# A change to a kernel

A Trainium2 kernel in Tile for eight cores. Each change is traced through the code before it is run; then its result is given, and at the end why.

## The inputs

From the reference program:

~~~python
D_MODEL = 1024
BATCH = 1
SEQ = 256
DEPTH = 2
N_HEADS = 16
N_KV_HEADS = 4
HEAD_DIM = D_MODEL // N_HEADS
KV_GROUP = N_HEADS // N_KV_HEADS
QKV_DIM = (N_HEADS + 2 * N_KV_HEADS) * HEAD_DIM
SCALE = HEAD_DIM ** -0.5
GRID_W = 64
ROPE_THETA = 10000.0
ROPE_AXIS_DIM = HEAD_DIM // 2
Q_BLOCK = 128
WINDOW = 128
N_MIXERS = 2
N_REL_BUCKETS = 32
REL_MAX_DIST = 128
N_GROUPS = 4
EXPERTS_PER_GROUP = 4
N_EXPERTS = N_GROUPS * EXPERTS_PER_GROUP
TOP_K_IN_GROUP = 2
D_EXPERT = D_MODEL // 2
NORM_EPS = 1e-6
NEG_INF = -1e30
kernel_name = 'hybrid_axial_window_gqa_hier_moe_encoder'
_drawn_inputs = setup_float32
def setup_float32(seed: int = 0) -> dict:
    key = jax.random.key(0)
    ks = jax.random.split(key, 16)
    f32 = jnp.float32
    nrm = lambda k, shape, scale: jax.random.normal(k, shape, f32) * scale
    return {
        'x': nrm(ks[0], (BATCH, SEQ, D_MODEL), 1.0),
        'ln_mix': 1.0 + nrm(ks[1], (DEPTH, D_MODEL), 0.02),
        'w_qkv': nrm(ks[2], (DEPTH, D_MODEL, QKV_DIM), D_MODEL ** -0.5),
        'q_norm': 1.0 + nrm(ks[3], (DEPTH, HEAD_DIM), 0.02),
        'k_norm': 1.0 + nrm(ks[4], (DEPTH, HEAD_DIM), 0.02),
        'w_o': nrm(ks[5], (DEPTH, N_HEADS * HEAD_DIM, D_MODEL), (N_HEADS * HEAD_DIM) ** -0.5),
        'rel_bias': nrm(ks[6], (N_HEADS, N_REL_BUCKETS), 0.5),
        'sinks': nrm(ks[7], (DEPTH // N_MIXERS, N_HEADS), 0.5),
        'ln_ffn': 1.0 + nrm(ks[8], (DEPTH, D_MODEL), 0.02),
        'w_group': nrm(ks[9], (DEPTH, D_MODEL, N_GROUPS), D_MODEL ** -0.5),
        'w_expert': nrm(ks[10], (DEPTH, D_MODEL, N_EXPERTS), D_MODEL ** -0.5),
        'w1': nrm(ks[11], (DEPTH, N_EXPERTS, D_MODEL, D_EXPERT), D_MODEL ** -0.5),
        'w3': nrm(ks[12], (DEPTH, N_EXPERTS, D_MODEL, D_EXPERT), D_MODEL ** -0.5),
        'w2': nrm(ks[13], (DEPTH, N_EXPERTS, D_EXPERT, D_MODEL), D_EXPERT ** -0.5),
    }
def setup_float32(seed=0):
    import zlib
    import numpy as np
    out = dict(_drawn_inputs(seed))
    spreads = {}
    factors = {'ln_mix': 8.0, 'q_norm': 3.485, 'k_norm': 8.0, 'sinks': 8.0}
    for name, (base, spread) in spreads.items():
        noise = np.random.default_rng([zlib.crc32(name.encode()), seed]).standard_normal(out[name].shape)
        drawn = base * np.exp(spread * noise) if base else spread * noise
        out[name] = __import__('jax').numpy.asarray(drawn.astype(out[name].dtype))
    for name, factor in factors.items():
        out[name] = (out[name] * factor).astype(out[name].dtype)
    return out
def setup_inputs():
    return {k: jnp.asarray(v).astype(jnp.bfloat16) for k, v in setup_float32(0).items()}
~~~

## The kernel

This version passes the check below. Parts that the changes do not touch are left out, as marked.

~~~python
import math
import numpy as np
import ml_dtypes
import concourse.bass as bass
from concourse import mybir
F32 = mybir.dt.float32
F16 = mybir.dt.float16
BF = mybir.dt.bfloat16
ACT = mybir.ActivationFunctionType
ALU = mybir.AluOpType
AX = mybir.AxisListType
GROUPS = [list(range(8))]
W_START, W_QKV, W_QKV2, W_NORM, W_NORM2, W_SOFT, W_WO, W_WO2, W_ROUTE, W_SLOT, W_SUM, W_SUM2 = 5, 1, 5, 1, 1, 6, 2, 1, 6, 3, 4, 5
DEPTH = 4
A_END, B_END = (8, 9), (13, 15)
APART = 2.0**83
C = 64
SHARD8 = ("core_a", "core_b", "hbm")
def input_shard_spec():
    return {
        "x": (None, SHARD8, None),
        "rel_bias": (SHARD8, None),
        "sinks": (None, SHARD8),
        "w1": (None, SHARD8, None, None),
        "w3": (None, SHARD8, None, None),
        "w2": (None, SHARD8, None, None),
    }
def _t5_bucket(rel):
    nb, max_exact = 16, 8
    ret = np.where(rel > 0, nb, 0)
    n = np.abs(rel)
    large = max_exact + (
        np.log(np.maximum(n, 1).astype(np.float32) / np.float32(max_exact))
        / np.float32(math.log(128 / max_exact))
        * np.float32(nb - max_exact)
    ).astype(np.int32)
    large = np.minimum(large, nb - 1)
    return ret + np.where(n < max_exact, n, large)
def _constants():
# ... lines 40 to 44 left out
    rotm[rot, p] = 1.0
    block = (p[:, None] // 64 == p[None, :] // 64).astype(np.float32)
    pos = np.arange(256)
    row, col = pos // 64, pos % 64
    fr = 10000.0 ** (-(np.arange(16, dtype=np.float32) * 2.0 / 32.0))
    ar, ac = row[:, None] * fr[None], col[:, None] * fr[None]
    cos = np.concatenate([np.cos(ar), np.cos(ar), np.cos(ac), np.cos(ac)], 1).astype(np.float32).T
    sin = np.concatenate([-np.sin(ar), np.sin(ar), -np.sin(ac), np.sin(ac)], 1).astype(np.float32).T
# ... lines 53 to 57 left out
    perm[p, 32 * jj + 16 * T + q] = 1.0
    upper = (p[:, None] <= p[None, :]).astype(np.float32)
    iota = np.tile(np.arange(1, C + 1, dtype=np.float32), (128, 1))
    rel = np.arange(512) - 255
    onehot = np.zeros((33, 512), np.float32)
    bk = _t5_bucket(rel)
    for u in range(512):
        if abs(rel[u]) <= 128:
            onehot[bk[u], u] = 1.0
        else:
            onehot[32, u] = 1.0
    bc = np.zeros((128, 128), np.float32)
    bc[0:4] = (p // 32)[None, :] == np.arange(4)[:, None]
    t32 = p % 32
    sel = (t32[:, None] == t32[None, :]).astype(np.float32) / 1024
    b16 = np.concatenate([ident, bc, rotm, block, sel, perm, upper, iota, ident[::-1], perm.T], 1).astype(ml_dtypes.bfloat16)
    return f32, onehot.astype(ml_dtypes.bfloat16), b16
def kernel(tc, ins, outs):
# ... lines 76 to 78 left out
    d_one = nc.inline_tensor(conehot, name="k_one")
    d_b16 = nc.inline_tensor(cb16, name="k_b16")
    d_tv = nc.dram_tensor("tv_scratch", [2, 512], BF)
    ET = mybir.EngineType
    with (
        tc.sbuf_pool(name="w", bufs=1) as wp,
        tc.sbuf_pool(name="k", bufs=1) as kp,
        tc.sbuf_pool(name="x", bufs=1) as xp,
        tc.sbuf_pool(name="s", bufs=1) as sp,
        tc.psum_pool(name="ps", bufs=7) as pp,
        tc.psum_pool(name="wps", bufs=1) as wps,
    ):
        def bank(dt=F32, n=512):
            return pp.tile([128, n], dt, name="bank", tag="bank")
        r_hi = xp.tile([128, 8, 256], BF, name="r_hi")
        r_lo = xp.tile([128, 8, 256], BF, name="r_lo")
        r_ss = xp.tile([1, 8, 32], F32, name="r_ss")
        r_o = xp.tile([128, 8, 32], F16, name="r_o")
        r_h = xp.tile([128, 8, 256], BF, name="r_h")
        r_m = xp.tile([128, 2, 2], F16, name="r_m")
        r_c = xp.tile([128, 2, 2], F32, name="r_c")
        r_y = xp.tile([128, 8, 256], F16, name="r_y")
        r_out = xp.tile([128, 8, 256], BF, name="r_out")
        shared = [b[:] for b in (r_hi, r_lo, r_ss, r_o, r_h, r_m, r_c, r_y, r_out)]
        warm_ps = wps.tile([128, 512], F32, name="warm_ps")
        xin = kp.tile([128, 256], BF, name="xin")
        kb = kp.tile([128, 9 * 128 + C], BF, name="kb")
        gvec = kp.tile([16, 128], BF, name="gvec")
        qvec = kp.tile([4, 128], BF, name="qvec")
        wz = kp.tile([128, 512], BF, name="wz")
        nc.vector.memset(wz[:], 1.0)
        xrow = sp.tile([32, 1024], BF, name="xrow", tag="pt")
        gvec2 = kp.tile([16, 128], BF, name="gvec2")
        pid = nc.sync.partition_id()
        kvh = pid // 2
        nc.scalar.dma_start(out=xrow[:], in_=ins["x"][0])
        nc.scalar.dma_start(out=gvec[:], in_=ins["ln_mix"][:, :].rearrange("i (k c) -> (i k) c", c=128))
        nc.scalar.dma_start(out=kb[:, 0:128], in_=d_b16[:, 0:128])
        nc.vector.memset(qvec[:], 0.0)
        for w, u, nm in ((0, 0, "q_norm"), (0, 1, "q_norm"), (1, 0, "k_norm")):
            nc.gpsimd.dma_start(out=qvec[2 * w : 2 * w + 2, 64 * u : 64 * u + 64], in_=ins[nm][:, :])
        nc.scalar.preload_act_table_set("natural_log_exp_and_others")
        idb, bcb, rotb, blockb = (kb[:, 128 * i : 128 * i + 128] for i in range(4))
        flipb = kb[:, 896 + C : 1024 + C]
        wqkv = wp.tile([128, 8, 256], BF, name="wqkv")
        wo = wp.tile([128, 8, 1024], BF, name="wo")
        w1, w3, w2 = [], [], []
        for i in range(2):
            w1.append(wp.tile([128, 2, 8, 512], BF, name=f"w1{i}"))
            w3.append(wp.tile([128, 2, 8, 512], BF, name=f"w3{i}"))
            w2.append(wp.tile([128, 2, 4, 1024], BF, name=f"w2{i}"))
        def load_qkv(i):
            src = ins["w_qkv"][i].rearrange("(k p) c -> p k c", p=128)
            return [
                (wqkv[:, :, 128:192], src[:, :, bass.ds(kvh * 64 + 1024, 64)]),
                (wqkv[:, :, 192:256], src[:, :, bass.ds(kvh * 64 + 1280, 64)]),
                (wqkv[:, 0:4, 0:128], src[:, 0:4, bass.ds(pid * 128, 128)]),
                (wqkv[:, 4:8, 0:128], src[:, 4:8, bass.ds(pid * 128, 128)]),
            ]
        def load_wo(i):
            src = ins["w_o"][i].rearrange("(k p) c -> p k c", p=128)
            return [(wo[:, k, :], src[:, k, :]) for k in range(8)]
        def load_w13(i):
            ls = []
            for e in range(2):
                for wt, nm in ((w1, "w1"), (w3, "w3")):
                    src = ins[nm][i, e].rearrange("(k p) c -> p k c", p=128)
                    ls += [(wt[i][:, e, k : k + 2, :], src[:, k : k + 2, :]) for k in range(0, 8, 2)]
            return ls
        def load_w2(i):
            ls = []
            for m in (0, 2):
                for n in range(2):
                    for e in range(2):
                        src = ins["w2"][i, e].rearrange("(k p) c -> p k c", p=128)
                        cs = slice(512 * n, 512 * n + 512)
                        ls.append((w2[i][:, e, m : m + 2, cs], src[:, m : m + 2, cs]))
            return ls
        def after(inst, dep, why):
            tc.add_manual_dep(
                inst.ins,
                dep.ins.name,
                mybir.DependencyInfo(mybir.DependencyClass.Sync, mybir.DependencyReason.DATA),
                reason=why,
            )
        in_flight = []
        def stream(pieces, dep=None):
            for out, src in pieces:
                d = nc.sync.dma_start(out=out, in_=src)
                if dep is not None:
                    after(d, dep, "weights behind the exchange")
                    dep = None
                if len(in_flight) >= DEPTH:
                    after(d, in_flight[-DEPTH], "few weight loads in flight")
                in_flight.append(d)
        kf = kp.tile([128, 512], F32, name="kf")
        km = kp.tile([128, 640], F32, name="km")
        kh = kp.tile([128, 4 * 128 + C], F16, name="kh")
        grow = kp.tile([4, 2, 256], BF, name="grow")
        sinkb = kp.tile([1, 2], BF, name="sinkb")
        wrb = kp.tile([128, 2, 8, 20], BF, name="wrb")
        rbt = kp.tile([33, 2], BF, name="rbt")
        oneh = kp.tile([33, 512], BF, name="oneh")
        rot32, block32, sel32 = km[:, 0:128], km[:, 128:256], km[:, 256:384]
        ident32, unperm32 = km[:, 384:512], km[:, 512:640]
        cosT, sinT = kf[:, 0:256], kf[:, 256:512]
        perm16, upper16 = kh[:, 0:128], kh[:, 128:256]
        iota16 = kh[:, 256 : 256 + C]
        ident16, ones16 = kh[:, 256 + C : 384 + C], kh[:, 384 + C : 512 + C]
        eps = kp.tile([128, 1], F32, name="eps")
        ones32 = kp.tile([128, 128], F32, name="ones32")
        onesb = kp.tile([1, 128], BF, name="onesb")
        gT = kp.tile([128, 36], F32, name="gT")
        gln = kp.tile([128, 2, 256], F32, name="gln")
        sink = kp.tile([128, 2], F32, name="sink")
        wr = kp.tile([128, 2, 8, 24], F32, name="wr")
        tvs = kp.tile([2, 512], BF, name="tvs")
        biasm = kp.tile([128, 2, 384], BF, name="biasm")
        nc.vector.memset(eps[:], 1e-6)
        def warm(n, cols=512):
            for _ in range(n):
                nc.tensor.matmul(warm_ps[:, 0:cols], wz[:, 0:128], wz[:, 0:cols], start=True, stop=True)
        def router_loads(i):
            nc.gpsimd.dma_start(out=wrb[:, i, :, 0:4], in_=ins["w_group"][i].rearrange("(k p) g -> p k g", p=128))
            nc.gpsimd.dma_start(out=wrb[:, i, :, 4:20], in_=ins["w_expert"][i].rearrange("(k p) g -> p k g", p=128))
        def router_constants(i):
            g = gT[:, 16 + 8 * i : 24 + 8 * i].unsqueeze(2).to_broadcast([128, 8, 20])
            nc.gpsimd.tensor_mul(wr[:, i, :, 0:20], wrb[:, i], g)
            nc.gpsimd.tensor_scalar(wr[:, i, :, 20:24], wr[:, i, :, 0:4], APART, None, op0=ALU.mult)
        def constant_loads():
            nc.gpsimd.dma_start(out=kf[0:64, :], in_=d_f32[0:64, :])
            nc.gpsimd.tensor_copy(out=km[:, 0:384], in_=kb[:, 256:640])
            for j in range(4):
                nc.gpsimd.dma_start(out=xin[32 * j : 32 * j + 32, :], in_=ins["x"][0, :, 256 * j : 256 * j + 256])
            nc.gpsimd.dma_start(out=kb[:, 640 : 896 + C], in_=d_b16[:, 640 : 896 + C])
            nc.gpsimd.tensor_copy(out=kh[:, 0 : 256 + C], in_=kb[:, 640 : 896 + C])
            nc.gpsimd.tensor_copy(out=ident16, in_=idb)
            nc.gpsimd.dma_start(out=grow[:], in_=ins["ln_ffn"][:, :].rearrange("i (j c) -> j i c", j=4))
            router_loads(0)
        def bias_loads():
            nc.gpsimd.dma_start(out=sinkb[:], in_=ins["sinks"][0:1, :])
            with nc.allow_non_contiguous_dma(reason="small"):
                nc.gpsimd.dma_start(out=rbt[0:32, :], in_=ins["rel_bias"][:, :].rearrange("h b -> b h"))
            nc.gpsimd.dma_start(out=oneh[:], in_=d_one[:, :])
        def ffn_constants():
            gp = bank()
            nc.tensor.matmul(gp[:], bcb[0:4], grow[:].rearrange("j v c -> j (v c)"), start=True, stop=True)
            nc.scalar.copy(gln[:].rearrange("p v c -> p (v c)"), gp[:])
        def bias_constants():
            tvp = bank()
            nc.tensor.matmul(tvp[0:2, :], rbt[:], oneh[:], start=True, stop=True)
            nc.scalar.copy(tvs[:], tvp[0:2, :])
            skp = bank()
            nc.tensor.matmul(skp[:, 0:2], onesb[:], sinkb[:], start=True, stop=True)
            nc.scalar.copy(sink[:], skp[:, 0:2])
            nc.gpsimd.dma_start(out=d_tv[:, :], in_=tvs[:])
        def bias_tiles():
            src = bass.AP(tensor=d_tv[:, :].tensor, offset=0, ap=[[1, 128], [512, 2], [1, 384]])
            nc.gpsimd.dma_start(out=biasm[:], in_=src)
        with (
            tc.collective(replica_groups=GROUPS, shared_outs=shared, sems=20) as cc,
            tc.manual_schedule(engines={ET.PE, ET.Activation, ET.DVE, ET.SP, ET.Pool}),
        ):
            sems = iter(cc.sems)
            def send(out_ap, in_ap, **kw):
                s = next(sems)
                inc = cc.remote_dma_broadcast_einops(out_ap, in_ap, remote_sem=s, **kw)
                cc.wait_inc(s, inc, acquire=[out_ap])
            stream(load_qkv(0)[:3])
            nc.scalar.dma_start(out=gvec2[:], in_=ins["ln_ffn"][:, :].rearrange("i (k c) -> (i k) c", c=128))
            nc.vector.memset(ones32[:], 1.0)
            nc.vector.memset(onesb[:], 1.0)
            nc.vector.memset(rbt[:], -1e30)
            nc.vector.memset(ones16, 1.0)
            xres = xin
            xT = None
            nc.gpsimd.tensor_copy(out=ident32, in_=idb)
            warm(W_START)
            xTp = bank(BF, 1024)
            for k in range(8):
                c0 = 128 * (k % 2) + 32 * (k // 2)
                nc.tensor.transpose(xTp[:, c0 : c0 + 32], xrow[:, 128 * k : 128 * k + 128], idb[0:32, 0:32])
            gTp = bank(BF, 1024)
            nc.tensor.transpose(gTp[:, 0:16], gvec[:], idb[0:16, 0:16])
            nc.scalar.copy(gT[:, 0:16], gTp[:, 0:16])
            def evacuate(n, dst, src):
                if n % 2:
                    nc.scalar.copy(dst, src)
                else:
                    nc.vector.tensor_copy(out=dst, in_=src)
            shp = lambda ap: ap.rearrange("p (b j t) -> p b j t", b=2, j=4)
            flat = lambda ap: ap.rearrange("p b j t -> p (b j t)")
            for L in range(2):
                gmix = (
                    gT[:, 8 * L : 8 * L + 8].rearrange("p (j b) -> p b j", b=2).unsqueeze(3).to_broadcast([128, 2, 4, 32])
                )
                hhi = sp.tile([128, 2, 4, 32], BF, name="hhi")
                hlo = sp.tile([128, 2, 4, 32], BF, name="hlo")
                h32 = sp.tile([128, 2, 4, 32], F32, name="h32")
                if L == 0:
                    xT = sp.tile([128, 2, 4, 32], F32, name="xT", bufs=2)
                    hhi_i = nc.vector.tensor_mul(hhi[:], shp(xTp[:, 0:256]), gmix)
                    stream(load_qkv(0)[3:], hhi_i)
                    nc.sync.dma_start(out=kb[:, 128:640], in_=d_b16[:, 128:640])
                    nc.scalar.copy(flat(xT[:]), xTp[:, 0:256])
                else:
                    x2 = sp.tile([128, 2, 4, 32], F32, name="xT", bufs=2)
                    for T in range(2):
                        ts = slice(16 * T, 16 * T + 16)
                        nc.vector.tensor_add(
                            x2[:, :, :, ts], xT[:, :, :, ts], sT[T][:, 0:128].rearrange("p (b j q) -> p b j q", b=2, j=4)
                        )
                        nc.vector.tensor_mul(hhi[:, :, :, ts], x2[:, :, :, ts], gmix[:, :, :, ts])
                    xT = x2
                send(r_hi[:], flat(hhi[:]), repeat="R p f -> S p R f")
                nc.vector.tensor_mul(h32[:], xT[:], gmix)
                nc.vector.tensor_sub(hlo[:], h32[:], hhi[:])
                send(r_lo[:], flat(hlo[:]), repeat="R p f -> S p R f")
                sqx = sp.tile([128, 8, 32], F32, name="sqx")
                nc.scalar.activation(sqx[:].rearrange("p k t -> p (k t)"), flat(xT[:]), ACT.Square)
                ssp = bank()
                for k in range(8):
                    nc.tensor.matmul(ssp[0:1, 0:32], ones32[:, 0:1], sqx[:, k, :], start=k == 0, stop=k == 7)
                ssr = sp.tile([1, 32], F32, name="ssr")
                nc.scalar.copy(ssr[:], ssp[0:1, 0:32])
                send(r_ss[:], ssr[:], repeat="R p f -> S p R f")
                if L == 0:
                    constant_loads()
                    warm(W_QKV)
                else:
                    bias_tiles()
                    nc.gpsimd.dma_start(out=kb[:, 896 + C : 1152 + C], in_=d_b16[:, 896 + C : 1152 + C])
                    router_loads(1)
                    nc.gpsimd.tensor_copy(out=unperm32, in_=kb[:, 1024 + C : 1152 + C])
                    warm(W_QKV2)
                qp, kvp = bank(), bank()
                first_hi = None
                def project(pi, out, cols, ks=range(8)):
                    part = (r_hi, r_lo)[pi]
                    hv = part[:].rearrange("p r (b j t) -> p b j r t", b=2, j=4)
                    first = None
                    for k in ks:
                        mm = nc.tensor.matmul(
                            out[:, 0:256], wqkv[:, k, cols], hv[:, k % 2, k // 2], start=pi == 0 and k == 0, stop=pi == 1 and k == 7
                        )
                        first = first or mm
                    return first
                qcols, kvcols = slice(0, 128), slice(128, 256)
                first_hi = project(0, kvp, kvcols)
                project(0, qp, qcols)
                if L == 0:
                    nc.tensor.transpose(gTp[:, 16:32], gvec2[:], idb[0:16, 0:16])
                    nc.tensor.transpose(gTp[:, 32:36], qvec[:], idb[0:4, 0:4])
                    nc.scalar.copy(gT[:, 16:36], gTp[:, 16:36])
                    nc.vector.tensor_scalar_mul(gT[:, 32:34], gT[:, 32:34], 0.125)
                if L == 0:
                    stream(load_wo(0) + load_w13(0)[: A_END[0]], first_hi)
                else:
                    stream(load_wo(1) + load_w13(1)[: A_END[1]], first_hi)
                if L == 0:
                    nc.scalar.copy(kf[64:128, :], kf[0:64, :])
                er = sp.tile([1, 256], F32, name="er")
                erh = sp.tile([1, 256], BF, name="erh")
                erl = sp.tile([1, 256], BF, name="erl")
                ssf = r_ss[:].rearrange("p r t -> p (r t)")
                nc.vector.tensor_scalar(er[:], ssf, 1e-6 / 16, 64e-12, op0=ALU.mult, op1=ALU.add)
                nc.vector.tensor_copy(out=erh[:], in_=er[:])
                nc.vector.tensor_sub(erl[:], er[:], erh[:])
                s2q, s2k, rvp = bank(), bank(), bank()
                rv = sp.tile([128, 2], F32, name="rv")
                tl = lambda nm, p: sp.tile([128, 256], F32, name=nm, bufs=2)[p, :]
                class Norm:
                    def __init__(self, b):
                        self.p = p = (slice(0, 128), slice(0, 64))[b]
                        self.raw, self.s2 = (qp, kvp)[b][p, 0:256], (s2q, s2k)[b][p, 0:256]
                        self.g = gT[p, 32 + 2 * b + L : 33 + 2 * b + L]
                    def eps(self):
                        nc.tensor.matmul(self.s2, onesb[:, self.p], erh[:], start=True, stop=False)
                        nc.tensor.matmul(self.s2, onesb[:, self.p], erl[:], start=False, stop=False)
                    def square(self):
                        p = self.p
                        self.sq = tl("sq", p)
                        nc.scalar.activation(self.sq, self.raw, ACT.Square)
                        if L == 0:
                            self.t2 = tl("t2", p)
                            nc.vector.scalar_tensor_tensor(self.t2, self.raw, self.g, sinT[p, :], op0=ALU.mult, op1=ALU.mult)
                            if p.stop == 64:
                                self.cosine()
                    def cosine(self):
                        p = self.p
                        self.t1 = tl("t1", p)
                        nc.vector.scalar_tensor_tensor(self.t1, self.raw, self.g, cosT[p, :], op0=ALU.mult, op1=ALU.mult)
                    def sums(self):
                        p = self.p
                        nc.tensor.matmul(self.s2, block32[p, p], self.sq, start=False, stop=True)
                        self.ln = tl("ln", p)
                        nc.scalar.activation(self.ln, self.s2, ACT.Ln, scale=1.0 / 64)
                    def inverse(self):
                        self.rn = tl("rn", self.p)
                        nc.scalar.activation(self.rn, self.ln, ACT.Exp, scale=-0.5)
                    def rope(self):
                        if L == 0:
                            p = self.p
                            self.ro = bank()[p, 0:256]
                            nc.tensor.matmul(self.ro, rot32[p, p], self.t2, start=True, stop=True)
                    def rotate(self):
                        self.u = tl("u", self.p)
                        nc.vector.tensor_add(self.u, self.t1, self.ro)
                    def write(self, dst):
                        if L == 0:
                            nc.vector.tensor_mul(dst, self.u, self.rn)
                        else:
                            nc.vector.scalar_tensor_tensor(dst, self.raw, self.g, self.rn, op0=ALU.mult, op1=ALU.mult)
                qn, kn = Norm(0), Norm(1)
                qt = sp.tile([128, 256], F32, name="qt")
                kt = sp.tile([128, 256], F32, name="kt")
                vs = sp.tile([128, 256], F32, name="vs")
                vt = sp.tile([128, 2, 64], F16, name="vt")
                project(1, kvp, kvcols)
                kn.square()
                nc.vector.tensor_copy(out=vs[64:128, :], in_=kvp[64:128, 0:256])
                project(1, qp, qcols, range(5))
                kn.eps()
                qn.eps()
                project(1, qp, qcols, range(5, 8))
                qn.square()
                kn.sums()
                kn.inverse()
# ... lines 407 to 414 left out
                kn.write(kt[0:64, :])
                nc.scalar.copy(kt[64:128, :], kt[0:64, :])
                if L == 0:
                    qn.rotate()
                qn.write(qt[:])
                sc = [bank() for _ in range(4)]
                if L == 1:
                    for hd in range(2):
                        for i in range(2):
                            nc.tensor.matmul(
                                sc[2 * hd + i][:, 0:256], flipb, biasm[:, hd, 128 * (1 - i) : 128 * (1 - i) + 256],
                                start=True, stop=False, skip_group_check=True,
                            )
                for i in range(2):
                    nc.tensor.matmul(
                        rvp[:, 256 + i : 257 + i], ssf[:, 128 * i : 128 * i + 128], sel32[0:1, 0:1], start=True, stop=True
                    )
                    nc.tensor.transpose(
                        rvp[:, 384 + 64 * i : 448 + 64 * i], vs[64:128, 128 * i : 128 * i + 128], ident32[64:128, 64:128]
                    )
                nc.scalar.activation(rv[:], rvp[:, 256:258], ACT.Ln, bias=eps[:])
                nc.scalar.activation(rv[:], rv[:], ACT.Exp, scale=-0.5)
                for i in range(2):
                    nc.scalar.activation(vt[:, i, :], rvp[:, 384 + 64 * i : 448 + 64 * i], ACT.Copy, scale=rv[:, i : i + 1])
                warm(W_NORM if L == 0 else W_NORM2)
                for i in range(2):
                    for hd in range(2):
                        nc.tensor.matmul(
# ... lines 443 to 445 left out
                            start=L == 0,
                            stop=True,
                            skip_group_check=L == 1,
                        )
                nm = sp.tile([128, 4], F32, name="nm")
                es = sp.tile([128, 4], F32, name="es")
                den = sp.tile([128, 4], F32, name="den")
                pe = sp.tile([128, 4, 256], F16, name="pe")
                dg = sp.tile([128, 4, 128], F16, name="dg")
                pt = sp.tile([128, 2, 2, 2, 128], F16, name="pt")
                ot = sp.tile([128, 8, 32], F16, name="ot")
                ptps = [bank(), bank()]
                op = bank()
                warm(W_SOFT)
                for n in range(4):
                    nc.vector.tensor_reduce(nm[:, n : n + 1], sc[n][:, 0:256], axis=AX.X, op=ALU.max, negate=L == 0)
                    if L == 1 and n != 2:
                        ns = slice(2 if n == 3 else n, n + 1)
                        nc.vector.tensor_scalar(
                            nm[:, ns], nm[:, ns], sink[:, n // 2 : n // 2 + 1], -1.0, op0=ALU.max, op1=ALU.mult
                        )
                if L == 1:
                    nc.vector.tensor_add(
                        es[:].rearrange("p (h i) -> p h i", h=2),
                        nm[:].rearrange("p (h i) -> p h i", h=2),
                        sink[:].unsqueeze(2).to_broadcast([128, 2, 2]),
                    )
                def exps(hd):
                    for n in (2 * hd, 2 * hd + 1):
                        nc.scalar.activation(
                            pe[:, n, :],
                            sc[n][:, 0:256],
                            ACT.Exp,
                            bias=nm[:, n : n + 1],
                            accum_out=den[:, n : n + 1],
                        )
                def transposes(ns):
                    for n in ns:
                        hd, i = n // 2, n % 2
                        nc.vector.tensor_scalar(dg[:, n, :], ident16, den[:, n : n + 1], None, op0=ALU.mult)
                        for b in range(2):
                            nc.tensor.matmul(
                                ptps[2 * hd + b][:, 128 * i : 128 * i + 128],
                                pe[:, n, 128 * b : 128 * b + 128],
                                dg[:, n, :],
                                start=True,
                                stop=True,
                            )
                def inverse(ns):
                    if L == 1:
                        nc.vector.tensor_add(den[:, ns], den[:, ns], es[:, ns])
                    nc.vector.reciprocal(den[:, ns], den[:, ns])
                def copies(hd, engines):
                    for b, copy in enumerate(engines):
                        copy(out=pt[:, b, hd].rearrange("p i q -> p (i q)"), in_=ptps[2 * hd + b][:, 0:256])
# ... lines 501 to 523 left out
                if L == 1:
# ... lines 525 to 527 left out
                    x2 = sp.tile([128, 256], F32, name="xres", bufs=2)
# ... lines 529 to 547 left out
                x2 = sp.tile([128, 256], F32, name="xres", bufs=2)
                nc.vector.tensor_add(x2[:], xres[:], wn[:, 0:256])
                xres = x2
                junk = sp.tile([128, 256], F32, name="junk", tag="sqx")
                ss = sp.tile([128, 1], F32, name="ss")
                nc.scalar.activation(junk[:], xres[:], ACT.Square, accum_out=ss[:])
                xg32 = sp.tile([128, 256], F32, name="xg32")
# ... lines 555 to 559 left out
                xT = sp.tile([128, 2, 4, 32], F32, name="xT", bufs=2)
# ... lines 561 to 563 left out
                rs = sp.tile([128, 1], F32, name="rs")
                nc.scalar.activation(rs[:], sp1[:, 0:1], ACT.Ln, bias=eps[:])
                nc.scalar.activation(rs[:], rs[:], ACT.Exp, scale=-0.5)
                hb = sp.tile([128, 256], BF, name="hb")
# ... lines 568 to 573 left out
                cw = sp.tile([32, 8, 2], F32, name="cw")
                cm = sp.tile([32, 8, 2], F16, name="cm")
                el = sp.tile([32, 16], F32, name="el")
                nc.scalar.copy(el[:], lp[0:32, 4:20])
                gm = sp.tile([32, 1], F32, name="gm")
                nc.vector.reduce_max(gm[:], lp[0:32, 20:24], axis=AX.X)
                em = sp.tile([32, 4, 4], F32, name="em")
# ... lines 581 to 589 left out
                m8 = sp.tile([32, 8], F32, name="m8")
# ... lines 591 to 593 left out
                d16 = sp.tile([32, 16], F32, name="d16")
                nc.vector.tensor_scalar(d16[:], emf, m8[:, 0:1], None, op0=ALU.subtract)
                d4 = sp.tile([32, 4], F32, name="d4")
                nc.vector.tensor_scalar(d4[:], lp[0:32, 20:24], gm[:], 1.0 / APART, op0=ALU.subtract, op1=ALU.mult)
                ex = sp.tile([32, 16], F32, name="ex")
                nc.scalar.activation(ex[:], d16[:], ACT.Exp, scale=rs[0:32])
                ge = sp.tile([32, 4], F32, name="ge")
                gs = sp.tile([32, 1], F32, name="gs")
                nc.scalar.activation(ge[:], d4[:], ACT.Exp, scale=rs[0:32], accum_out=gs[:])
                nc.scalar.preload_act_table_set("silu_and_others")
                ws = sp.tile([32, 16], F32, name="ws")
                dn = sp.tile([32, 1], F32, name="dn")
# ... lines 606 to 617 left out
                psl = sp.tile([128, 2, 2], F16, name="psl")
                nc.vector.tensor_mul(psl[:], pps[:, 0:4].rearrange("p (T e) -> p T e", T=2), r_m[:])
                count = sp.tile([128, 1], mybir.dt.int32, name="count")
                flag = sp.tile([128, 1], mybir.dt.int32, name="flag")
                def onehots():
                    pg = sp.tile([128, 2, 2, C], F16, name="pg", bufs=2)
                    pw = sp.tile([128, 2, 2, C], F16, name="pw", bufs=2)
                    te = lambda ap: ap.rearrange("p T e -> p (T e)").unsqueeze(2).to_broadcast([128, 4, C])
                    tes = lambda ap: ap.rearrange("p T e s -> p (T e) s")
                    nc.vector.tensor_tensor(
                        tes(pg[:]), iota16.unsqueeze(1).to_broadcast([128, 4, C]), te(psl[:]), op=ALU.is_equal
                    )
                    nc.gpsimd.tensor_mul(tes(pw[:]), tes(pg[:]), te(r_c[:]))
                    return pg, pw
                yall = sp.tile([128, 2, 1024], F16, name="yall")
# ... lines 633 to 635 left out
                xg = sp.tile([128, 8, 128], BF, name="xg")
# ... lines 637 to 656 left out
                if L == 1:
# ... lines 658 to 663 left out
                    xp = sp.tile([128, 384], F32, name="xp")
                    nc.vector.tensor_copy(out=xp[0:64, 0:256], in_=xpp[0:64, 0:256])
                    nc.vector.tensor_copy(out=xp[:, 256:384], in_=xpp[:, 256:384])
                pwt = sp.tile([128, 2, 128], F16, name="pwt")
                hid = sp.tile([128, 2, 4, C], BF, name="hid")
                for e, ms in ((0, range(4)), (1, range(2)), (1, range(2, 4))):
# ... lines 670 to 688 left out
                    si = sp.tile([128, 4 * C], F32, name="si", bufs=2)
# ... lines 690 to 710 left out
                with tc.If(full > C):
# ... lines 712 to 721 left out
                    with tc.For_i(1, (full + (C - 1)) // C):
# ... lines 723 to 729 left out
                        pwtr = sp.tile([128, 2, 128], F16, name="pwtr")
                        nc.vector.tensor_copy(out=pwtr[:].rearrange("p T q -> p (T q)"), in_=pwtp[:, 0:256])
                        xgr = sp.tile([128, 8, 128], BF, name="xg")
# ... lines 733 to 746 left out
                        hidr = sp.tile([128, 8, C], BF, name="hid")
                        with tc.For_i(0, 2) as e:
                            with tc.For_i(0, 4) as m:
# ... lines 750 to 759 left out
                                si = sp.tile([128, 4 * C], F32, name="si", bufs=2)
# ... lines 761 to 764 left out
                        yr = sp.tile([128, 1024], F16, name="yr", tag="pe")
# ... lines 766 to 784 left out
                for T in range(2):
                    ys = sp.tile([128, 1024], F16, name="ys", bufs=2)
# ... lines 787 to 809 left out
                else:
                    xo = sp.tile([128, 256], BF, name="xo")
# ... lines 812 to 833 left out
~~~

## The check

Each version is built for the chip and then run in the instruction-level simulator with its race detector on. The run must end, and the outputs must be finite and agree with the reference within bounds. A version can fail by a data race, a semaphore race, a deadlock, NaN or inf, wrong values, a read of memory that it has not written, or a refusal by the build. The simulator fills memory that was never written with NaN and refuses most reads of bytes that still belong to an earlier tile. Tile gives a tile its slot at its first write; tiles of one tag take their slots in the order in which the code first writes them, while other ready work may be reordered; a deadlock over slots is found when the kernel is built.

## Change 1, to the kernel above

~~~diff
--- before.py
+++ after.py
@@ -10,7 +10,7 @@
 ALU = mybir.AluOpType
 AX = mybir.AxisListType
 GROUPS = [list(range(8))]
-W_START, W_QKV, W_QKV2, W_NORM, W_NORM2, W_SOFT, W_WO, W_WO2, W_ROUTE, W_SLOT, W_SUM, W_SUM2 = 5, 1, 5, 1, 1, 6, 2, 1, 6, 3, 4, 5
+W_START, W_QKV2, W_NORM, W_NORM2, W_SOFT, W_WO, W_WO2, W_ROUTE, W_SLOT, W_SUM, W_SUM2 = 5, 5, 1, 1, 6, 2, 1, 6, 3, 4, 5
 DEPTH = 4
 A_END, B_END = (8, 9), (13, 15)
 APART = 2.0**83
@@ -18,7 +18,6 @@
 SHARD8 = ("core_a", "core_b", "hbm")
 def input_shard_spec():
     return {
-        "x": (None, SHARD8, None),
         "rel_bias": (SHARD8, None),
         "sinks": (None, SHARD8),
         "w1": (None, SHARD8, None, None),
@@ -107,13 +106,14 @@
         qvec = kp.tile([4, 128], BF, name="qvec")
         wz = kp.tile([128, 512], BF, name="wz")
         nc.vector.memset(wz[:], 1.0)
-        xrow = sp.tile([32, 1024], BF, name="xrow", tag="pt")
+        xnat = sp.tile([128, 2, 1024], BF, name="xnat", tag="yall")
+        nc.sync.dma_start(out=xnat[:, 0], in_=ins["x"][0, 0:128, :])
         gvec2 = kp.tile([16, 128], BF, name="gvec2")
         pid = nc.sync.partition_id()
         kvh = pid // 2
-        nc.scalar.dma_start(out=xrow[:], in_=ins["x"][0])
+        nc.scalar.dma_start(out=kb[:, 0:128], in_=d_b16[:, 0:128])
+        nc.scalar.dma_start(out=xnat[:, 1], in_=ins["x"][0, 128:256, :])
         nc.scalar.dma_start(out=gvec[:], in_=ins["ln_mix"][:, :].rearrange("i (k c) -> (i k) c", c=128))
-        nc.scalar.dma_start(out=kb[:, 0:128], in_=d_b16[:, 0:128])
         nc.vector.memset(qvec[:], 0.0)
         for w, u, nm in ((0, 0, "q_norm"), (0, 1, "q_norm"), (1, 0, "k_norm")):
             nc.gpsimd.dma_start(out=qvec[2 * w : 2 * w + 2, 64 * u : 64 * u + 64], in_=ins[nm][:, :])
@@ -205,12 +205,11 @@
             g = gT[:, 16 + 8 * i : 24 + 8 * i].unsqueeze(2).to_broadcast([128, 8, 20])
             nc.gpsimd.tensor_mul(wr[:, i, :, 0:20], wrb[:, i], g)
             nc.gpsimd.tensor_scalar(wr[:, i, :, 20:24], wr[:, i, :, 0:4], APART, None, op0=ALU.mult)
-        def constant_loads():
+        def constant_loads(first_hi):
             nc.gpsimd.dma_start(out=kf[0:64, :], in_=d_f32[0:64, :])
             nc.gpsimd.tensor_copy(out=km[:, 0:384], in_=kb[:, 256:640])
-            for j in range(4):
-                nc.gpsimd.dma_start(out=xin[32 * j : 32 * j + 32, :], in_=ins["x"][0, :, 256 * j : 256 * j + 256])
-            nc.gpsimd.dma_start(out=kb[:, 640 : 896 + C], in_=d_b16[:, 640 : 896 + C])
+            d = nc.gpsimd.dma_start(out=kb[:, 640 : 896 + C], in_=d_b16[:, 640 : 896 + C])
+            after(d, first_hi, "constants behind the first weights")
             nc.gpsimd.tensor_copy(out=kh[:, 0 : 256 + C], in_=kb[:, 640 : 896 + C])
             nc.gpsimd.tensor_copy(out=ident16, in_=idb)
             nc.gpsimd.dma_start(out=grow[:], in_=ins["ln_ffn"][:, :].rearrange("i (j c) -> j i c", j=4))
@@ -236,7 +235,7 @@
             src = bass.AP(tensor=d_tv[:, :].tensor, offset=0, ap=[[1, 128], [512, 2], [1, 384]])
             nc.gpsimd.dma_start(out=biasm[:], in_=src)
         with (
-            tc.collective(replica_groups=GROUPS, shared_outs=shared, sems=20) as cc,
+            tc.collective(replica_groups=GROUPS, shared_outs=shared, sems=17) as cc,
             tc.manual_schedule(engines={ET.PE, ET.Activation, ET.DVE, ET.SP, ET.Pool}),
         ):
             sems = iter(cc.sems)
@@ -244,7 +243,12 @@
                 s = next(sems)
                 inc = cc.remote_dma_broadcast_einops(out_ap, in_ap, remote_sem=s, **kw)
                 cc.wait_inc(s, inc, acquire=[out_ap])
-            stream(load_qkv(0)[:3])
+            stream(load_qkv(0))
+            nc.sync.dma_start(out=kb[:, 128:640], in_=d_b16[:, 128:640])
+            for j in range(4):
+                nc.sync.dma_start(
+                    out=xin[32 * j : 32 * j + 32, :], in_=ins["x"][0, bass.ds(pid * 32, 32), 256 * j : 256 * j + 256]
+                )
             nc.scalar.dma_start(out=gvec2[:], in_=ins["ln_ffn"][:, :].rearrange("i (k c) -> (i k) c", c=128))
             nc.vector.memset(ones32[:], 1.0)
             nc.vector.memset(onesb[:], 1.0)
@@ -254,13 +258,17 @@
             xT = None
             nc.gpsimd.tensor_copy(out=ident32, in_=idb)
             warm(W_START)
-            xTp = bank(BF, 1024)
+            gTp = bank(BF, 1024)
+            xTp = [bank(BF, 1024) for _ in range(4)]
+            def transposes_x(i, k):
+                c0 = 256 * (k % 2) + 128 * i
+                nc.tensor.transpose(xTp[k // 2][:, c0 : c0 + 128], xnat[:, i, 128 * k : 128 * k + 128], idb)
             for k in range(8):
-                c0 = 128 * (k % 2) + 32 * (k // 2)
-                nc.tensor.transpose(xTp[:, c0 : c0 + 32], xrow[:, 128 * k : 128 * k + 128], idb[0:32, 0:32])
-            gTp = bank(BF, 1024)
+                transposes_x(0, k)
             nc.tensor.transpose(gTp[:, 0:16], gvec[:], idb[0:16, 0:16])
             nc.scalar.copy(gT[:, 0:16], gTp[:, 0:16])
+            for k in range(8):
+                transposes_x(1, k)
             def evacuate(n, dst, src):
                 if n % 2:
                     nc.scalar.copy(dst, src)
@@ -269,19 +277,27 @@
             shp = lambda ap: ap.rearrange("p (b j t) -> p b j t", b=2, j=4)
             flat = lambda ap: ap.rearrange("p b j t -> p (b j t)")
             for L in range(2):
-                gmix = (
-                    gT[:, 8 * L : 8 * L + 8].rearrange("p (j b) -> p b j", b=2).unsqueeze(3).to_broadcast([128, 2, 4, 32])
-                )
-                hhi = sp.tile([128, 2, 4, 32], BF, name="hhi")
-                hlo = sp.tile([128, 2, 4, 32], BF, name="hlo")
-                h32 = sp.tile([128, 2, 4, 32], F32, name="h32")
-                if L == 0:
-                    xT = sp.tile([128, 2, 4, 32], F32, name="xT", bufs=2)
-                    hhi_i = nc.vector.tensor_mul(hhi[:], shp(xTp[:, 0:256]), gmix)
-                    stream(load_qkv(0)[3:], hhi_i)
-                    nc.sync.dma_start(out=kb[:, 128:640], in_=d_b16[:, 128:640])
-                    nc.scalar.copy(flat(xT[:]), xTp[:, 0:256])
+                if L == 0:
+                    ssn = sp.tile([128, 2], F32, name="ssn")
+                    for i in range(2):
+                        junk = sp.tile([128, 1024], BF, name="sqj")
+                        nc.vector.scalar_tensor_tensor(
+                            junk[:], xnat[:, i], 1.0, xnat[:, i], op0=ALU.mult, op1=ALU.mult, accum_out=ssn[:, i : i + 1]
+                        )
+                    h_hi = [sp.tile([128, 4, 256], BF, name=f"h_hi{i}", tag="ys", bufs=2) for i in range(2)]
+                    h_lo = [sp.tile([128, 4, 256], BF, name=f"h_lo{i}", tag=("pe", "pt")[i]) for i in range(2)]
+                    for k in range(8):
+                        src = xTp[k // 2][:, 256 * (k % 2) : 256 * (k % 2) + 256]
+                        nc.scalar.activation(h_hi[k // 4][:, k % 4], src, ACT.Copy, scale=gT[:, k : k + 1])
+                        nc.vector.scalar_tensor_tensor(
+                            h_lo[k // 4][:, k % 4], src, gT[:, k : k + 1], h_hi[k // 4][:, k % 4], op0=ALU.mult, op1=ALU.subtract
+                        )
+                    moving = lambda pi, k: (h_hi, h_lo)[pi][k // 4][:, k % 4]
                 else:
+                    gmix = gT[:, 8:16].rearrange("p (j b) -> p b j", b=2).unsqueeze(3).to_broadcast([128, 2, 4, 32])
+                    hhi = sp.tile([128, 2, 4, 32], BF, name="hhi")
+                    hlo = sp.tile([128, 2, 4, 32], BF, name="hlo")
+                    h32 = sp.tile([128, 2, 4, 32], F32, name="h32")
                     x2 = sp.tile([128, 2, 4, 32], F32, name="xT", bufs=2)
                     for T in range(2):
                         ts = slice(16 * T, 16 * T + 16)
@@ -290,41 +306,39 @@
                         )
                         nc.vector.tensor_mul(hhi[:, :, :, ts], x2[:, :, :, ts], gmix[:, :, :, ts])
                     xT = x2
-                send(r_hi[:], flat(hhi[:]), repeat="R p f -> S p R f")
-                nc.vector.tensor_mul(h32[:], xT[:], gmix)
-                nc.vector.tensor_sub(hlo[:], h32[:], hhi[:])
-                send(r_lo[:], flat(hlo[:]), repeat="R p f -> S p R f")
-                sqx = sp.tile([128, 8, 32], F32, name="sqx")
-                nc.scalar.activation(sqx[:].rearrange("p k t -> p (k t)"), flat(xT[:]), ACT.Square)
-                ssp = bank()
-                for k in range(8):
-                    nc.tensor.matmul(ssp[0:1, 0:32], ones32[:, 0:1], sqx[:, k, :], start=k == 0, stop=k == 7)
-                ssr = sp.tile([1, 32], F32, name="ssr")
-                nc.scalar.copy(ssr[:], ssp[0:1, 0:32])
-                send(r_ss[:], ssr[:], repeat="R p f -> S p R f")
-                if L == 0:
-                    constant_loads()
-                    warm(W_QKV)
-                else:
+                    send(r_hi[:], flat(hhi[:]), repeat="R p f -> S p R f")
+                    nc.vector.tensor_mul(h32[:], xT[:], gmix)
+                    nc.vector.tensor_sub(hlo[:], h32[:], hhi[:])
+                    send(r_lo[:], flat(hlo[:]), repeat="R p f -> S p R f")
+                    sqx = sp.tile([128, 8, 32], F32, name="sqx")
+                    nc.scalar.activation(sqx[:].rearrange("p k t -> p (k t)"), flat(xT[:]), ACT.Square)
+                    ssp = bank()
+                    for k in range(8):
+                        nc.tensor.matmul(ssp[0:1, 0:32], ones32[:, 0:1], sqx[:, k, :], start=k == 0, stop=k == 7)
+                    ssr = sp.tile([1, 32], F32, name="ssr")
+                    nc.scalar.copy(ssr[:], ssp[0:1, 0:32])
+                    send(r_ss[:], ssr[:], repeat="R p f -> S p R f")
                     bias_tiles()
                     nc.gpsimd.dma_start(out=kb[:, 896 + C : 1152 + C], in_=d_b16[:, 896 + C : 1152 + C])
                     router_loads(1)
                     nc.gpsimd.tensor_copy(out=unperm32, in_=kb[:, 1024 + C : 1152 + C])
                     warm(W_QKV2)
+                    hv = [r[:].rearrange("p r (b j t) -> p b j r t", b=2, j=4) for r in (r_hi, r_lo)]
+                    moving = lambda pi, k: hv[pi][:, k % 2, k // 2]
                 qp, kvp = bank(), bank()
                 first_hi = None
                 def project(pi, out, cols, ks=range(8)):
-                    part = (r_hi, r_lo)[pi]
-                    hv = part[:].rearrange("p r (b j t) -> p b j r t", b=2, j=4)
                     first = None
                     for k in ks:
                         mm = nc.tensor.matmul(
-                            out[:, 0:256], wqkv[:, k, cols], hv[:, k % 2, k // 2], start=pi == 0 and k == 0, stop=pi == 1 and k == 7
+                            out[:, 0:256], wqkv[:, k, cols], moving(pi, k), start=pi == 0 and k == 0, stop=pi == 1 and k == 7
                         )
                         first = first or mm
                     return first
                 qcols, kvcols = slice(0, 128), slice(128, 256)
                 first_hi = project(0, kvp, kvcols)
+                if L == 0:
+                    constant_loads(first_hi)
                 project(0, qp, qcols)
                 if L == 0:
                     nc.tensor.transpose(gTp[:, 16:32], gvec2[:], idb[0:16, 0:16])
@@ -340,11 +354,16 @@
                 er = sp.tile([1, 256], F32, name="er")
                 erh = sp.tile([1, 256], BF, name="erh")
                 erl = sp.tile([1, 256], BF, name="erl")
-                ssf = r_ss[:].rearrange("p r t -> p (r t)")
+                s2q, s2k, rvp = bank(), bank(), bank()
+                if L == 0:
+                    for i in range(2):
+                        nc.tensor.transpose(rvp[0:1, 128 * i : 128 * i + 128], ssn[:, i : i + 1], ident32)
+                    ssf = rvp[0:1, 0:256]
+                else:
+                    ssf = r_ss[:].rearrange("p r t -> p (r t)")
                 nc.vector.tensor_scalar(er[:], ssf, 1e-6 / 16, 64e-12, op0=ALU.mult, op1=ALU.add)
                 nc.vector.tensor_copy(out=erh[:], in_=er[:])
                 nc.vector.tensor_sub(erl[:], er[:], erh[:])
-                s2q, s2k, rvp = bank(), bank(), bank()
                 rv = sp.tile([128, 2], F32, name="rv")
                 tl = lambda nm, p: sp.tile([128, 256], F32, name=nm, bufs=2)[p, :]
                 class Norm:
@@ -426,13 +445,17 @@
                                 start=True, stop=False, skip_group_check=True,
                             )
                 for i in range(2):
-                    nc.tensor.matmul(
-                        rvp[:, 256 + i : 257 + i], ssf[:, 128 * i : 128 * i + 128], sel32[0:1, 0:1], start=True, stop=True
-                    )
+                    if L == 1:
+                        nc.tensor.matmul(
+                            rvp[:, 256 + i : 257 + i], ssf[:, 128 * i : 128 * i + 128], sel32[0:1, 0:1], start=True, stop=True
+                        )
                     nc.tensor.transpose(
                         rvp[:, 384 + 64 * i : 448 + 64 * i], vs[64:128, 128 * i : 128 * i + 128], ident32[64:128, 64:128]
                     )
-                nc.scalar.activation(rv[:], rvp[:, 256:258], ACT.Ln, bias=eps[:])
+                if L == 0:
+                    nc.scalar.activation(rv[:], ssn[:], ACT.Ln, bias=eps[:], scale=1.0 / 1024)
+                else:
+                    nc.scalar.activation(rv[:], rvp[:, 256:258], ACT.Ln, bias=eps[:])
                 nc.scalar.activation(rv[:], rv[:], ACT.Exp, scale=-0.5)
                 for i in range(2):
                     nc.scalar.activation(vt[:, i, :], rvp[:, 384 + 64 * i : 448 + 64 * i], ACT.Copy, scale=rv[:, i : i + 1])
~~~

### Trace

1. The hunks in order.
 - Constants: `W_QKV` dropped, the other eleven names keep their values.
 - Shard spec: `"x"` dropped, so `ins["x"]` is the full [1,256,1024] on each core.
 - Prologue: `xrow` (tag "pt") replaced by `xnat` [128,2,1024] BF, tag "yall"; two DMAs, SP and ACT.
 - `constant_loads(first_hi)`: xin loads removed, the `kb[:, 640:...]` DMA gains an edge.
 - Collective: sems 20 to 17.
 - Stream: all four `load_qkv(0)` pieces, `kb[:,128:640]` and four xin DMAs on SP.
 - Transposes: `gTp` and four `xTp` banks.
 - L == 0: new `ssn`, `sqj`, `h_hi` (tag "ys"), `h_lo` (tags "pe", "pt"); the three sends stay in L == 1 only.
 - `project` uses `moving`; `ssf` for L == 0 comes from `rvp`; `rv` from `ssn`.

2. Names and semaphores. `W_QKV` was read only in the removed `warm(W_QKV)`. Layer 0 loses three `send` calls (r_hi, r_lo, r_ss), each of which took one `next(sems)` and carried its own `cc.wait_inc`. 20 - 3 = 17, so the iterator's supply falls by exactly what is no longer used. No orphan wait remains, and r_hi, r_lo and r_ss are read only in layer 1, after their sends.

3. Token and feature order. For k=0, i=0 the columns are 0:128 of xTp[0]; k=3, i=1 gives c0 = 256+128 = 384 of xTp[1]; k=7, i=1 gives 384 of xTp[3]. The slice `256*(k%2) : +256` then holds tokens 0..255 of feature block k. Weights `wqkv[:, k, cols]` are rows 128k+p, the same block. `gT[:, k]` is row k of "(i k) c" with i=0, layer 0's ln_mix. The old layout gave column 32r+t, the same token order. Closed.

4. Arithmetic. `h_hi` is bf16(x·g) and `h_lo` is x·g - h_hi, matching the old pair. `ssn[p,i]` sums 1024 squares of token 128i+p, as r_ss did over eight chunks. The rv path had `sel32[0:1,0:1]` = 1/1024 through a matmul; it now has `scale=1.0 / 1024` with the same `bias=eps[:]`. The fp32 transpose [128,1] with `ident32` gives [1,128] in F32 rvp; `ident32` was written by Pool's copy of idb. Values agree, taking `accum_out` on `scalar_tensor_tensor` to be a sum; the Trainium skill does not say which of its forms carry an accumulator.

5. Do PSUM slots run out? First writes: xTp[0..3], gTp, then kvp, qp: seven of seven. The next is rvp, whose slot comes from an xTp bank after `h_lo` at k=1 on DVE, which needs only earlier ACT and PE work. rvp, s2k, s2q, qp, kvp and two `ro` banks make seven again. The four `sc` banks are first written after the norm writes. No cycle.

6. Can ACT at k=1 and DVE at k=0 read xTp[0] together? The Trainium skill's PSUM page makes two engines on one bank and quadrant an error, reads included. Tile's bank tracker serializes any same-bank pair of two engines within a tensor, which closes this.

7. Queue order. Pool issues the kf DMA, then copies km from `kb[:, 256:640]`, which SP loads. Its next DMA waits on `first_hi`; that matmul needs wqkv, h_hi and gT, none of them behind Pool's waiting DMA. ident32's copy is earlier on Pool. SP's four weight pieces meet `len(in_flight)` of 0 to 3, below DEPTH, so they carry no wait. `xin` uses `pid`, a register taken on `nc.sync`, and the DMAs are on SP. xin is written before `xres` is first added. No deadlock.

8. Slot reuse. xnat 2·1024·2 = 4096 equals yall; h_hi 2048 equals ys, two slots; h_lo 2048 equals pe and pt. Their readers (the PE transposes of xnat, the squares, DVE's read of h_hi for h_lo, project passes 0 and 1) come before the later first writes of pe, pt, yall and ys. `sqj` and `ssn`, however, are new tags: 2048 and 8 bytes (32 padded). No tag disappears, because hhi, hlo, h32, sqx and ssr still serve layer 1. Does that fit?

9. Bytes per partition, each tag times its bufs, padded to 32.
 - wp: wqkv 4096, wo 16384, w1, w3 and w2 32768 each: 118784.
 - kp: xin 512, kb 2432, gvec, qvec and gvec2 768, wz 1024, kf 2048, km 2560, kh 1152, grow 1024, sinkb 32, wrb 640, rbt 32, oneh 1024, eps 32, ones32 512, onesb 256, gT 160, gln 2048, sink 32, wr 1536, tvs 1024, biasm 1536: 20384.
 - xp: five tiles of 4096, r_ss 1024, r_o 512, r_m and r_c 64: 22080.

10. sp before the change.
 - pt 2048, hhi and hlo 1024, h32 1024, xT 2048, sqx 1024, ssr 128, er 1024, erh and erl 1024, rv 32: 9376.
 - Six `tl` names at 2048: 12288, running 21664. qt, kt and vs 3072, vt 256, nm, es and den 96: 25088.
 - pe 2048, dg 1024, ot 512, xres 2048, ss 32, xg32 1024, rs 32, hb 512: 32320.
 - Router and count tiles, cw to flag, 704: 33024.
 - pg and pw 2048, yall 4096, xg 2048, xp 1536, pwt 512, hid 1024, si 2048, pwtr 512, ys 4096, xo 512: 51456.

11. The passing version therefore prints 118784 + 20384 + 22080 + 51456 = 212704. The Trainium skill's SBUF page gives 224 KiB active less 16 KiB of DMA-descriptor scratch, about 208 KiB, or 212992. The passing kernel fits with 288 bytes to spare. After the change the sum is 212704 + 2048 + 32 = 214784, which is 1792 over. Dropping the padding from the small tiles cannot decide it: their padding totals below about 1 KiB. Tiles in left-out lines could only raise the sum. All four SBUF pools are open in one `with`, so no pool returns its space before another takes it.

12. Weighing. The data path, semaphore count, PSUM slots and queue order all close. What remains is `junk = sp.tile([128, 1024], BF, name="sqj")`, a tag of its own where the other new large tiles reuse existing slots. Allocation happens at build, before any run, so it would be met first on every schedule. The uncertainty is whether the usable limit is exactly 208 KiB, since the page says approximately. The forecast is a refusal by the build for lack of SBUF space.

Verdict before the run: the build refuses it (chance of passing: 33 in 100).

### Result

The version was refused by the build.

~~~text
ValueError: Not enough space for pool "s" with 52.28125 kb per partition, max_allocated=0 in MemoryType.SB. There was 50.375 kb per partition left
Pool allocated at kernel.py:96
~~~

## Trying a fix

Step 12 names the fault, the separate tag of `sqj`. The message's 52.28125 kb for pool "s" is 53536 bytes, which is step 10's 51456 plus step 8's 2080. The 50.375 kb left is 51584 bytes, 1952 too few; sharing 2048 bytes cures it.

~~~diff
--- before.py
+++ after.py
@@ -281,5 +281,5 @@
                     ssn = sp.tile([128, 2], F32, name="ssn")
                     for i in range(2):
-                        junk = sp.tile([128, 1024], BF, name="sqj")
+                        junk = sp.tile([128, 1024], BF, name="sqj", tag="xg")
                         nc.vector.scalar_tensor_tensor(
                             junk[:], xnat[:, i], 1.0, xnat[:, i], op0=ALU.mult, op1=ALU.mult, accum_out=ssn[:, i : i + 1]
~~~

`xg` is 2048 bytes with one buffer and is first written long after the squares, so `junk` fits its slot without enlarging it. Pool "s" falls to 51488 bytes, 96 under the limit. Both `junk` tiles are written by DVE and never read, so no slot cycle arises. What remains is the risk the refusal hid: `accum_out` on `scalar_tensor_tensor`, the new PSUM order and the left-out lines. These weigh less than the exact space match. Chance of passing: 80 in 100.

The patched version passed the check.

The run confirms that sharing the `xg` slot brings pool "s" under its limit, and the rest of change 1 passes with it. For the check, the patch cures the fault. It keeps the whole change and gives up only a separate slot: the first write of `xg` must follow the squares. The lines that write and read `xg` are left out, so its place after the squares is read from where the tile is made, and the pass bears it out. The patched version was not run on a chip, and the run does not test the hunks of the change one by one.

## Why change 1 failed

The rule that decides the case is that of tags in a pool: without `offset=`, tiles share slots only under one tag, a tile without `tag=` opens a tag under its own name, and every tag takes its full padded size for each of its buffers. A short lifetime gives nothing back to another tag.

All SBUF pools are open together, so "s" gets only what w, k and x leave. Before the change its tags fitted, with 128 bytes to spare, and that margin cannot hold a new large scratch tile.

On a chip. The build refuses this version, so no program exists and nothing reaches a chip.

The trace in hindsight. The forecast was right, by the right cause. Steps 8 to 10 decided it: "`sqj` and `ssn`, however, are new tags", then the byte sums. Step 10's total for the passing "s" pool agrees exactly with the request less the two new tags.

Step 11 is false at "288 bytes to spare": the room was 128. It is false again at "1792 over": the shortfall is 1,952. It took 208 KiB, 212,992 bytes, as the limit; the step 9 sums plus the room that was left give 212,832, and the printed lines do not explain the other 160 bytes. The page says only about 208 KiB.

The result settles step 12's doubt about the limit. The patched version, which passed, keeps the semaphore count and PSUM banks that steps 2 and 5 closed. No run showed a second fault.

To carry over. When a change adds scratch tiles to a pool that nearly fills SBUF, give each new name without a `tag=` its full padded size and add the pools up in bytes; keep in mind that the limit on the skill page is approximate when the margin is a few hundred bytes.
